# A change to a kernel

A Trainium2 kernel in raw Bass for eight cores. Each change is traced through the code before it is run; then its result is given, and at the end why.

## The inputs

From the reference program:

~~~python
D_MODEL = 1024
BATCH = 32
SEQ = 2048
DEPTH = 1
N_META = 16
D_CONV = D_MODEL
CONV_WIDTH = 3
GLA_HEADS = 4
DK = D_MODEL // 2
DV = D_MODEL
HEAD_K = DK // GLA_HEADS
HEAD_V = DV // GLA_HEADS
GATE_RANK = 16
GATE_NORMALIZER = 16.0
CHUNK = 64
EPS = 1e-6
IN_SPLITS = (D_CONV, D_CONV, D_CONV, D_CONV, DK, DK, DV, DV, GATE_RANK, GATE_RANK, D_MODEL, D_MODEL)
N_IN = sum(IN_SPLITS)
kernel_name = "hybrid_gated_shortconv_bigla_block"
def setup_inputs(seed: int = 0) -> dict:
    key = jax.random.key(seed)
    ks = jax.random.split(key, 16)
    nrm = lambda k, shape, scale: jax.random.normal(k, shape, jnp.float32) * scale
    return {
        "x": nrm(ks[0], (BATCH, SEQ, D_MODEL), 1.0),
        "meta_tokens": nrm(ks[1], (N_META, D_MODEL), 1.0),
        "norm_pre": 1.0 + nrm(ks[2], (DEPTH, D_MODEL), 0.05),
        "w_in": nrm(ks[3], (DEPTH, D_MODEL, N_IN), D_MODEL ** -0.5),
        "conv_w": nrm(ks[4], (DEPTH, CONV_WIDTH, D_CONV), CONV_WIDTH ** -0.5),
        "w_gate_fwd": nrm(ks[5], (DEPTH, GATE_RANK, DK), GATE_RANK ** -0.5),
        "b_gate_fwd": nrm(ks[6], (DEPTH, DK), 0.1),
        "w_gate_bwd": nrm(ks[7], (DEPTH, GATE_RANK, DK), GATE_RANK ** -0.5),
        "b_gate_bwd": nrm(ks[8], (DEPTH, DK), 0.1),
        "gla_norm": 1.0 + nrm(ks[9], (DEPTH, HEAD_V), 0.05),
        "w_out_conv": nrm(ks[10], (DEPTH, D_CONV, D_MODEL), D_CONV ** -0.5),
        "w_out_gla": nrm(ks[11], (DEPTH, DV, D_MODEL), DV ** -0.5),
        "w_merge_out": nrm(ks[12], (DEPTH, D_MODEL, D_MODEL), D_MODEL ** -0.5),
        "norm_post": 1.0 + nrm(ks[13], (DEPTH, D_MODEL), 0.05),
    }
~~~

## The kernel

This version passes the check below. Parts that the changes do not touch are left out, as marked.

~~~python
import numpy as np
import ml_dtypes
from contextlib import ExitStack
import concourse.bass as bass
import concourse.mybir as mybir
from concourse.bass_utils import run_bass_kernel_spmd
F32 = mybir.dt.float32
BF16 = mybir.dt.bfloat16
U16 = mybir.dt.uint16
AF = mybir.ActivationFunctionType
ALU = mybir.AluOpType
N_CORES = 8
# ... lines 13 to 15 left out
KB = 1024
# ... lines 17 to 49 left out
class Gauge:
    def __init__(self, name):
        self.name, self.waits, self.us, self.nbytes, self.func = name, [], 0.0, 0, None
    def wait_ge(self, unit, value):
        self.waits.append(unit)
    def follows(self, *unit):
        self.waits.append(unit)
    def then_inc(self, sem, n):
        return self
# ... lines 59 to 64 left out
    def transpose(self, out, in_, identity):
        return self.spend(0.056)
# ... lines 67 to 69 left out
        elif func in (AF.Silu, AF.Tanh):
# ... lines 71 to 102 left out
        self.engine, self.place, self.bank, self.before = {}, {}, {}, {}
    def add(self, unit, engines, rank):
        self.units.append((unit, engines, rank))
    def make(self, gauge_of):
        end, due, cands = {}, {}, {e: [] for e in self.order}
        after, missing, users = {}, {}, {}
# ... lines 109 to 140 left out
        for u, engines, _ in self.units:
# ... lines 142 to 222 left out
class Waiter:
    def __init__(self, e):
        self.e, self.seen = e, {}
    def wait_ge(self, sem, value):
        if self.seen.get(sem.name, 0) < value:
            self.e.wait_ge(sem, value)
            self.seen[sem.name] = value
    def follows(self, *unit):
        pass
def build_program(NB):
    nc = bass.Bass("TRN2", target_bir_lowering=False, dynamic_dma_scratch_size=2048)
    def din(name, shape, dt=F32):
        return nc.dram_tensor(name, list(shape), dt, kind="ExternalInput").ap()
# ... lines 236 to 255 left out
    REG = {}
# ... lines 257 to 260 left out
        REG[name] = sb(name, [128, size // 2], BF16)
    def at(region, off, n, dt=BF16, p=(0, 128)):
        size = 4 if dt == F32 else 2
        ap = REG[region][p[0]:p[1], off // 2:(off + n * size) // 2]
        return ap if dt == BF16 else ap.bitcast(dt)
# ... lines 266 to 268 left out
    ident = sb("ident", [128, 128], BF16)
# ... lines 270 to 283 left out
    CONST = {"gbias": (gbias[:], gbias_d), "gpre": (gpre[:], gpre_d), "ident": (ident[:], ident_d),
# ... lines 285 to 288 left out
    def onT(j, t, n):
# ... lines 290 to 316 left out
    def kin(s, h, d, a=0, n=1024):
        return at("GR", slot(s, h) + d * 2048 + a * 2, n)
# ... lines 319 to 332 left out
    def ktf(t, a, n):
        return at("KT" if t == 0 else "MT", a * 2, n)
    def ktb(t, a, n):
        return at("KT", KB + t * 512 + a * 2, n)
# ... lines 337 to 362 left out
    def sum_buf(b, hh, what, n, c, m=512):
        if what == "u" and not (b and hh):
            return at("GR", 32 * KB + "T1 T2 T3 T4".split().index(n) * 4096 + c * 1024, m)
# ... lines 366 to 368 left out
        if what == "o":
            return at("GR", off + (32 * KB if hh else 0), m) if b or not hh else at("OS", off, m)
        return at("OS" if what == "u" else "AT", off, m)
    def view(hh, what, c, s):
        if what == "u":
            return strips("uT", 2048, c, hh * 1024 + s * 512)
        if what == "o":
            return strips("onT", 2048, c, hh * 1024 + s * 512)
# ... lines 377 to 387 left out
    def part_buf(i, s):
        return at("ON" if i else "KT" if s else "TF", 0, 512, F32)
# ... lines 390 to 408 left out
    def mT(d, a, n):
        return at("GR", 16 * KB + d * 2048 + a * 2, n)
# ... lines 411 to 413 left out
    def xres(hh, il):
        i = il % NXR[hh]
        return at("ycT", i * 4096, 1024, F32) if hh else at("GR", 32 * KB + i * 4096, 1024, F32)
    def yout(hh, il):
        i = il % NY[hh]
        return at("OS", i * 4096, 1024, F32) if hh else at("GR", 40 * KB + i * 4096, 1024, F32)
# ... lines 420 to 434 left out
    LOADS = {"W1": [], "W2": [], "KT": []}
# ... lines 436 to 440 left out
        before = []
# ... lines 442 to 464 left out
    def reserve_groups(b, hh):
        for p in range(4):
            for g in range(4):
                x = group_no(g, p)
                reserve("W2", ("a", b, hh, g, p), (g, p), "a", 10 * KB if x % 2 else 0, 4096, ("s6", b, hh, g, p, "m6"), False)
                reserve("W2", ("b", b, hh, g, p), (g, p), "b", 7168 if x % 2 else 4096, 3072, ("s6", b, hh, g, p, "m3"), False)
    for b in range(NB):
# ... lines 472 to 486 left out
        for s in range(4):
            reserve("W2", ("v", b, s), ("v", s), "v", 10 * KB, 4096, ("v", b, s, 1, 3), b == 0)
# ... lines 489 to 515 left out
        return "wl", pool, LOADED[key]
    def w_whole(pool, n):
        blk, kind, off, size, _, _ = LOADS[pool][n]
        return at(pool, off, size // 2 if kind in "ab" else BLK_OFF[blk][1])
# ... lines 520 to 525 stand in the diff
        return "s6", b, hh, 2, 3, "m3"
    def y_last(b, hh):
        return "s6", b, hh, 1, 3, "m3"
    def o_last(b, hh):
        return "s6", b, hh, 3, 3, "m3"
    def half_before(b, s, h):
        return (b, s, 0) if h else (b, s - 1, 1) if s else (b - 1, 3, 1)
    def slot_free(b, s, h):
# ... lines 534 to 537 left out
        if not b:
            return [("sc", 0, 15)] if h or s else []
# ... lines 540 to 547 left out
    def banks_of(u):
        if u[0] in ("s6", "pg"):
            return 1 if u[-1] in ("m1", "m2", "m5") else 0
        return {"t7": 2, "g": 2, "mst": 1}.get(u[0], 1)
    def freed_by(u):
        k = u[0]
        if k == "s6":
            b, hh, g, p, m = u[1:]
            return {"m1": fin(b, hh, g, p, 1, 0), "m2": ("fo", b, hh, g, p, 0, 0), "m5": ("fo", b, hh, g, p, 0, 1)}[m]
# ... lines 557 to 564 stand in the diff
            return "bs", u[1], u[2], u[3], 0 if u[3] == 7 else 1
        return ({"mtr": "mev", "mlr": "mle", "mg": "mgx", "mk": "mke", "mktr": "mkt", "mv": "mve", "mst": "mse",
                 "lr": "lre", "g": "gx", "k": "ke", "q": "qe", "v": "ve", "S": "cpp", "O": "nm", "r": "rsl",
                 "cc": "cca", "cx": "cxm", "z": "zs", "cb": "cbm", "t7": "sc7"}[k],) + u[1:]
    plan = Plan(banks_of, freed_by)
    book = {"sems": None}
    def signal(u):
# ... lines 572 to 574 left out
        if k == "st" and plan.engine.get(u) == "sp":
            return "st", "d", u[2] % 4
        if k in ("ft",):
            return "ft", u[4] if u[1] else 0
        if k == "bt":
            return "bt", u[3] % 2
        if k == "ox":
            return "ox", u[3] % 2, u[4]
        if k == "wl":
            _, kind, off, _, first, _ = LOADS[u[1]][u[2]]
            return "wl", u[1], kind, off, "cast" if first else "dma"
        if k == "wb":
            _, kind, off, _, _, _ = LOADS[u[1]][u[2]]
# ... lines 588 to 595 left out
            return ("const", "tables") if u[1] in TABLES else u
        if k in ("sms", "xm"):
            return k, "sp"
# ... lines 599 to 605 stand in the diff
    NX = 18
    NTR = 16
    TABLES = ("smask", "convw", "maskb", "glag")
    DMAS = ("x", "ft", "bt", "ox", "wl", "wb", "pl", "ps", "ldx", "yst", "const", "woc", "wo", "tfi", "sms", "xm", "cwg")
    def done(*u):
        if book["sems"] is None:
            return u, 0
        return book["sems"][signal(u)], book["value"][u]
    def sig(*u):
        if book["sems"] is None:
            return None, 0
        return book["sems"][signal(u)], 16 if u[0] in DMAS or signal(u)[:2] == ("st", "d") else 1
    def halfway(engine):
        return (None, 0) if book["sems"] is None else (book["sems"]["halfway", engine], 1)
    def bank(*u):
        return bank_ap(plan.bank[u][0] if u in plan.bank else 0)
    def pair(*u):
        return psp[plan.bank[u][0] // 2 if u in plan.bank else 0]
    def bank_free(q, *u):
        for o in plan.before.get(u, ()):
            q.wait_ge(*done(*freed_by(o)))
    def tensor_program(e, q, order):
        def tokens(b, t, n):
            for i in range(t // 128, (t + n - 1) // 128 + 1):
                q.wait_ge(*done("st", b, i))
# ... lines 631 to 634 left out
        for u in order:
            kind, a = u[0], u[1:]
            bank_free(q, *u)
            if u in CHAIN:
                q.follows(*CHAIN[u])
            if kind == "stp":
                q.wait_ge(*done("sc", 0, a[0]))
                q.wait_ge(*done("const", "ident"))
                out = bank(*u).bitcast(BF16)
# ... lines 644 to 649 stand in the diff
                q.wait_ge(*done("const", "ident"))
                out = bank(*u).bitcast(BF16)
                for k in range(8):
                    last = e.transpose(out[:, k * 16:(k + 1) * 16], metau[:, k * 128:(k + 1) * 128], ident[0:16, 0:16])
# ... lines 654 to 672 left out
            elif kind == "mktr":
                q.wait_ge(*done("mkin", a[0]))
                e.transpose(bank(*u).bitcast(BF16)[0:16, 0:128], kinm, ident[:]).then_inc(*sig(*u))
# ... lines 676 to 686 left out
            elif kind == "lr":
# ... lines 688 to 690 left out
                if b:
                    q.follows("s6", b - 1, 1, 3, 3, "m7")
# ... lines 693 to 699 left out
            elif kind == "g":
# ... lines 701 to 703 left out
                if s or h:
                    q.follows("eq", *half_before(b, s, h), d)
# ... lines 706 to 710 left out
            elif kind in ("k", "q"):
# ... lines 712 to 714 left out
                if s or h:
                    q.follows(kind + "m", *half_before(b, s, h), 1)
                elif b:
                    q.follows(*((("s6", b - 1, 1, 3, 3, "m4"), o_last(b - 1, 1)) if kind == "k" else
                                (("t7", b - 1, 1, 0), ("t7", b - 1, 1, 1)))[blk])
                project(bank(*u), (kind, b, s), h * 1024 + blk * 512, 512).then_inc(*sig(*u))
            elif kind == "v":
                b, s, h, pr = a
                q.wait_ge(*done(*w_load(("v", b, s))))
                tokens(b, h * 1024 + pr * 256, 256)
                for f in slot_free(b, s, h):
                    q.follows(*f)
                if b and not s and not h:
                    q.follows("t7", b - 1, 1, 4 + pr)
                for z in range(2):
                    t = h * 1024 + (pr * 2 + z) * 128
                    for k in range(8):
                        last = e.matmul(bank(*u)[:, z * 256:(z + 1) * 256], lhsT=uT(k, t, 128), rhs=w_ap(("v", b, s), k * 256, 256),
                                        start=k == 0, stop=k == 7)
# ... lines 734 to 740 stand in the diff
                for z in range(1 if (h, pr) == (1, 3) else 2):
                    i = pr * 2 + z
                    last = e.matmul(bank(*u)[:, z * 256:(z + 1) * 256], lhsT=ktf(pr // 2 if b else 0, i % 4 * 128, 128),
                                    rhs=vbuf(s, h, i), start=True, stop=True)
                last.then_inc(*sig(*u))
            elif kind == "S":
                b, s, n = a
                h, n1 = int(n < 4), 7 - 2 * (n % 4)
                q.follows("P", b, s, 1, 3)
                if n >= 2:
                    q.follows("O", b, s, n - 2)
                for d in range(2):
                    q.wait_ge(*done("km", b, s, h, d))
                    q.wait_ge(*done("qm", b, s, h, d))
                for d in range(2):
                    for z in range(2):
                        c = (n1 - z) * 128
                        last = e.matmul(bank(*u)[:, d * 256 + z * 128:d * 256 + z * 128 + 128], lhsT=kin(s, h, d, c, 128),
                                        rhs=qin(s, h, d, c, 128), start=True, stop=True)
                last.then_inc(*sig(*u))
# ... lines 761 to 767 stand in the diff
                for z in range(1 if n == 7 else 2):
                    q.wait_ge(*done("ve", b, s, h, (n1 - z) // 2))
                    last = e.matmul(bank(*u)[:, z * 256:(z + 1) * 256], lhsT=ktb(n % 2, (1 - z) * 128, 128), rhs=vbuf(s, h, n1 - z),
                                    start=True, stop=True)
                last.then_inc(*sig(*u))
            elif kind == "O":
# ... lines 774 to 776 left out
                q.follows("Pb", b, s, n)
# ... lines 778 to 786 left out
                        q.wait_ge(*done("be", b, s, (n * 2 + z - 1) // 2, (z + 1) % 2))
                        last = e.matmul(out, lhsT=qin(s, h, 1, i * 128, 128), rhs=at("SB", (n * 2 + z) % 5 * 512, 256),
                                        start=False, stop=True)
                last.then_inc(*sig(*u))
# ... lines 791 to 797 stand in the diff
                b, hh, j, p = a
                c, n = CUTS[hh][p]
                q.wait_ge(*done(*w_load((kind, b, hh, j))))
# ... lines 801 to 808 left out
            elif kind in ("z", "cb"):
# ... lines 810 to 812 left out
                if kind == "cb":
                    q.follows("zm", b, hh, j, n)
                project(bank(*u), (kind, b, hh, j), hh * 1024 + n * 512, 512).then_inc(*sig(*u))
            elif kind == "s6":
                b, hh, g, p, m = a
                me = (b, hh, g, p)
                q.follows("P", b, 3, 1, 3)
# ... lines 820 to 830 left out
                src = "uyuo"[g]
                if what[0] == "T":
                    for c in (0, 1):
                        q.wait_ge(*done("t" + src, b, hh, c, "T1 T3 T2 T4".split().index(what)))
                elif src == "u":
                    tokens(b, hh * 1024, 1024)
                else:
                    for j in range(0, 4) if what[1] == "1" else range(4, 8):
                        n = int(what[2] == "2")
                        q.wait_ge(*(done(*conv_out(b, hh, j, n)) if src == "y" else done("rm", b, j, hh * 2 + n)))
                out = bank("s6", *me, "m2" if m == "m2" else "m5" if m in ("m5", "m3") else "m1")
                for c in range(4):
                    if what[0] == "B":
                        rhs = view(hh, src, 4 * (what[1] == "2") + c // 2 * 2, what[2] == "2")[:, c % 2, :]
                    elif what == "T3" and src != "u":
                        rhs = view(hh, src, c // 2 * 2, 1)[:, c % 2, :]
                    else:
                        rhs = sum_buf(b, hh, src, what, c)
# ... lines 849 to 892 left out
    def copy_to(e, out, in_, scale=None):
        if e is nc.scalar or e.__class__ is Gauge and e.name == "act":
            return e.activation(out=out, in_=in_, func=AF.Copy, scale=scale) if scale is not None else e.activation(out=out, in_=in_, func=AF.Copy)
        if scale is None:
            return e.tensor_copy(out=out, in_=in_)
        on_pool = e is nc.gpsimd or e.__class__ is Gauge and e.name == "pool"
        return e.tensor_scalar(out=out, in0=in_, scalar1=scale, scalar2=1.0 if on_pool else None, op0=ALU.mult,
                               op1=ALU.mult if on_pool else ALU.bypass)
    def evacuate(e, q, u):
        kind, a = u[0], u[1:]
        if kind == "st":
            _, i = a
# ... lines 905 to 910 stand in the diff
            if b:
                q.wait_ge(*done(*fin(b - 1, 1, 2, 3, 0, 1)))
            for g in range(4):
                last = copy_to(e, lr_rows(g, h), bank("lr", b, h)[32 * g:32 * g + 16, 0:512])
            last.then_inc(*sig(*u))
        elif kind in ("ke", "qe"):
# ... lines 917 to 919 left out
            if s or h:
                for d in range(2):
                    q.wait_ge(*done(me + "m", *half_before(b, s, h), d))
            elif b:
                q.wait_ge(*done(*y_last(b - 1, 1)))
                for i in (6, 7):
                    q.wait_ge(*done("st", b, i))
            out = kraw(blk * 512, 512) if me == "k" else qraw(blk * 512, 512)
            copy_to(e, out, bank(me, b, s, h, blk)[:, 0:512], None if me == "k" else 128.0 ** -0.5).then_inc(*sig(*u))
        elif kind == "ve":
            b, s, h, pr = a
            q.wait_ge(*done("v", b, s, h, pr))
            for f in slot_free(b, s, h):
                q.wait_ge(*done(*f))
            copy_to(e, vbuf(s, h, pr * 2, 512), bank("v", b, s, h, pr)[:, 0:512]).then_inc(*sig(*u))
        elif kind == "fe":
# ... lines 936 to 939 left out
            if t == 0:
                q.wait_ge(*done(*(("tfi", b, s) if b else ("mse", s))))
                copy_to(e, sf(s, h, i), tf(1)).then_inc(*sig(*u))
            else:
                q.wait_ge(*done("fs", b, s, (t - 1) // 8, (t - 1) % 8))
                q.wait_ge(*done("ek", b, s, (t - 1) // 8, 0))
                copy_to(e, sf(s, h, i), tf((t + 1) % 2), dc(s, (t - 1) // 8, 0, (t - 1) % 8)).then_inc(*sig(*u))
        elif kind == "be":
# ... lines 948 to 955 left out
            copy_to(e, at("SB", (t + 1) % 5 * 512, 256), tb((t + 1) % 2), dc(s, h, 1, n1 - z)).then_inc(*sig(*u))
        elif kind in ("tu", "ty", "to"):
            b, hh, c, n = a
            what, c2 = kind[1], 2 * c
            if n == 0 and kind == "tu":
                tokens = range(hh * 8, hh * 8 + 8)
                for i in tokens:
                    q.wait_ge(*done("st", b, i))
# ... lines 964 to 974 left out
            elif n == 0 and kind == "ty":
# ... lines 976 to 978 left out
                if hh:
                    q.wait_ge(*done(*y_last(b, 0)))
                    if b + 1 < NB:
                        for i in (6, 7):
                            q.wait_ge(*done("st", b + 1, i))
                else:
                    for d in range(2):
                        q.wait_ge(*done("qm", b, 3, 1, d))
                        q.wait_ge(*done("km", b, 3, 1, d))
            elif n == 0:
# ... lines 989 to 997 left out
                else:
                    q.wait_ge(*done("O", b, 3, 7))
                    if not b:
                        q.wait_ge(*done("sc", 0, 15))
# ... lines 1002 to 1019 left out
        elif kind == "zp":
# ... lines 1021 to 1023 left out
            q.wait_ge(*done("t2", *a))
# ... lines 1025 to 1045 left out
        elif kind in ("pc0", "pc5"):
            n, = a
            if kind == "pc0":
# ... lines 1049 to 1051 left out
                if n < 2:
                    q.wait_ge(*done("st", 0, 15))
                    q.wait_ge(*done("st", 0, 14))
                    q.wait_ge(*done("st", 0, 13))
                    q.wait_ge(*done("st", 0, 12))
                copy_to(e, prep_out(n, 2, 3), prep_raw(n, 0, 3)).then_inc(*sig(*u))
            else:
                q.wait_ge(*done("pc0", n))
                q.wait_ge(*done("pc3", n))
                copy_to(e, prep_out(n, 0, 2), prep_raw(n, 2, 2)).then_inc(*sig(*u))
# ... lines 1062 to 1068 left out
    def scalar_program(e, q, order):
        halves = []
        for u in order:
            kind, a = u[0], u[1:]
            if kind in ("sa", "msq"):
                if kind == "sa":
                    b, i = a
                    _, src, two = x_buf(b, i)
                    q.wait_ge(*done("x", b, i))
                    if b == 0:
                        q.follows("mtab")
                        if i >= 4:
                            q.wait_ge(*done("st", 0, i - 4))
                    elif i % 8 >= 2:
                        q.wait_ge(*done("st", b, i - 2))
# ... lines 1084 to 1086 left out
                else:
                    q.wait_ge(*done("xm"))
                    src, out, acc_ = metax, metau, stat_of("m", 0)[0:16, 0:1]
                e.activation(out=out, in_=src, func=AF.Square, scale=1.0 / 32.0, accum_out=acc_).then_inc(*sig(*u))
# ... lines 1091 to 1121 left out
            elif kind == "gx":
# ... lines 1123 to 1125 left out
                if s or h:
                    q.wait_ge(*done("ek", *half_before(b, s, h), d))
                    q.wait_ge(*done("eq", *half_before(b, s, h), d))
                elif b:
                    for i in (4, 5):
                        q.wait_ge(*done("sc", b, i))
# ... lines 1132 to 1137 left out
            elif kind == "ek":
# ... lines 1139 to 1146 left out
                e.activation(out=kin(s, h, d), in_=e1(d), func=AF.Exp, scale=1.0 / 16.0)
# ... lines 1148 to 1155 left out
            elif kind == "sm":
                b, s, n = a
                q.wait_ge(*done("S", b, s, n))
                pb, ps_, pn = (b, s, n - 2) if n >= 2 else (b, s - 1, n + 6) if s else (b - 1, 3, n + 6)
                if pb >= 0:
                    q.wait_ge(*done("sq", pb, ps_, pn))
# ... lines 1162 to 1174 left out
            elif kind == "rsl":
# ... lines 1176 to 1182 left out
                src = part_source(q, b, "r", j, n) if b and n >= 2 else bank("r", b, j, n)[:, 0:512]
                if not (b and n >= 2):
                    q.wait_ge(*done("r", b, j, n))
                e.activation(out=rs_buf(n % 2), in_=src, func=AF.Silu).then_inc(*sig(*u))
            elif kind == "gs":
                b, x, i, s = a
                q.wait_ge(*done("pg", b, x, {(0, 0): "m1", (0, 1): "m6", (1, 1): "m7"}[(i, s)]))
                if x:
# ... lines 1191 to 1198 stand in the diff
                    q.wait_ge(*done(*fin(b, 0, 3, 3, 0, 0)))
                e.activation(out=part_buf(i, s), in_=bank("pg", b, x, "m1"), func=AF.Copy).then_inc(*sig(*u))
            elif kind == "cca":
# ... lines 1202 to 1222 left out
            elif kind == "zs":
# ... lines 1224 to 1228 left out
                src = part_source(q, b, "z", j, n) if paired(b, hh, j) else bank("z", *a)[:, 0:512]
                if not paired(b, hh, j):
                    q.wait_ge(*done("z", *a))
                e.activation(out=szb(n), in_=src, func=AF.Silu).then_inc(*sig(*u))
# ... lines 1233 to 1238 left out
            elif kind == "th":
                b, hh, g, p, i, s = a
                me = (b, hh, g, p)
                if (i, s) == (1, 0):
                    q.wait_ge(*done("s6", *me, "m4"))
                    src = bank("s6", *me, "m1")
                else:
                    q.wait_ge(*done("fo", *a))
                    src = quarter(hh, g, i, s)
                if (i, s) in ((1, 0), (0, 1)):
                    merge_free(q, b, hh, g, p, i, s)
                e.activation(out=acc(g, i, s), in_=src, func=AF.Tanh, scale=0.5).then_inc(*sig(*u))
# ... lines 1251 to 1279 left out
    def merge_free(q, b, hh, g, p, i, s):
# ... lines 1281 to 1288 left out
        for n in range(2):
            if g < 2 and s == 0:
                q.wait_ge(*done(*conv_out(*conv_before(b, 8 + c[2], 1), n)))
            elif g < 2:
                q.wait_ge(*done("t2", *c, n))
# ... lines 1294 to 1298 left out
    def quarter_free(q, b, hh, g, p, i, s):
# ... lines 1300 to 1307 left out
        elif g in GATE:
# ... lines 1309 to 1322 left out
        elif hh:
            if s == 1 and i == 0:
                q.wait_ge(*done("P", b, 3, 1, 3))
# ... lines 1326 to 1333 stand in the diff
                if not b:
                    q.wait_ge(*done("wb", "W1", LOADED[key]))
    def vector_program(e, q, order):
        def scaled(out, in0, scalar, in1, op0, op1):
            return e.scalar_tensor_tensor(out=out, in0=in0, scalar=scalar, in1=in1, op0=op0, op1=op1)
        for u in order:
# ... lines 1340 to 1343 left out
            elif kind == "sc":
                b, i = a
                _, src, two = x_buf(b, i)
                q.wait_ge(*done("sb", b, i))
                q.wait_ge(*done("const", "gpre"))
                if b or i:
                    q.follows("sc", b if i else b - 1, i - 1 if i else 15)
                scaled(split(us_buf(b, i), two), src, stat_of("x", i)[:, 2:3], split(gpre[:], two), ALU.mult, ALU.mult).then_inc(*sig(*u))
# ... lines 1352 to 1394 left out
            elif kind in ("km", "qm"):
                b, s, h, d = a
                k = kind == "km"
# ... lines 1398 to 1400 left out
                out = (kin if k else qin)(s, h, d)
                e.tensor_tensor(out=out, in0=out, in1=kraw() if k else qraw(), op=ALU.mult).then_inc(*sig(*u))
            elif kind == "fs":
                b, s, h, i = a
                t = h * 8 + i
                add = bank("P", b, s, h, i // 2)[:, i % 2 * 256:i % 2 * 256 + 256]
                q.wait_ge(*done("P", b, s, h, i // 2))
# ... lines 1408 to 1419 left out
            elif kind == "bs":
# ... lines 1421 to 1423 left out
                add = bank("Pb", b, s, n)[:, z * 256:(z + 1) * 256]
                q.wait_ge(*done("Pb", b, s, n))
# ... lines 1426 to 1451 left out
            elif kind == "nm":
                b, s, n = a
                q.wait_ge(*done("rs", b, s, n))
# ... lines 1455 to 1462 stand in the diff
                    last = scaled(at("ON", n % 2 * KB + (1 - z) * 512, 256), bank("O", b, s, n)[:, z * 256:(z + 1) * 256],
                                  stat_of("o", n)[:, 2 + z:3 + z], glag[:], ALU.mult, ALU.mult)
                last.then_inc(*sig(*u))
            elif kind == "rm":
# ... lines 1467 to 1474 stand in the diff
                c, n = CUTS[hh][p]
                q.wait_ge(*done("cx", *a))
                q.wait_ge(*done("cca", *a))
# ... lines 1478 to 1481 left out
                if old:
                    q.wait_ge(*done("ed", *old))
                    for m in range(2):
                        q.wait_ge(*done("t2", *old, m))
# ... lines 1486 to 1489 left out
            elif kind in ("t0", "t2"):
# ... lines 1491 to 1495 left out
                else:
                    q.wait_ge(*done("t0", *a))
                scaled(tcb(n), pv(j, x + n * 512, 512), convw[:, j, x:x + 1], tcb(n), ALU.mult, ALU.add).then_inc(*sig(*u))
            elif kind == "cbm":
# ... lines 1500 to 1502 left out
                if hh and j < 2:
                    for i in (12, 13, 14, 15):
                        q.wait_ge(*done("st", b, i))
# ... lines 1506 to 1511 left out
                elif j >= 6:
                    for i in range(8, 16):
                        q.wait_ge(*done("st", 0, i))
                e.tensor_tensor(out=yc(hh, j, n * 512, 512), in0=bank("cb", *a)[:, 0:512], in1=tcb(n), op=ALU.mult).then_inc(*sig(*u))
            elif kind == "gf":
# ... lines 1517 to 1519 left out
                src = bank("pg", b, x, "m2" if (i, s) == (0, 0) else "m5")
                e.tensor_tensor(out=part_buf(i, s), in0=src, in1=part_buf(i, s), op=ALU.add).then_inc(*sig(*u))
            elif kind == "fo":
# ... lines 1523 to 1526 left out
                src = bank("s6", *me, "m2" if (i, s) == (0, 0) else "m5")
                e.tensor_tensor(out=quarter(hh, g, i, s), in0=src, in1=quarter(hh, g, i, s), op=ALU.add).then_inc(*sig(*u))
            elif kind == "si":
                b, hh, g, p, i, s = a
                me = (b, hh, g, p)
                if (i, s) == (1, 0):
                    q.wait_ge(*done("s6", *me, "m4"))
                    src = bank("s6", *me, "m1")
                else:
                    q.wait_ge(*done("fo", *a))
                    src = quarter(hh, g, i, s)
                q.wait_ge(*done("th", b, hh, g - 1, p, i, s))
                scaled(acc(g, i, s), acc(g, i, s), 1.0, src, ALU.add, ALU.mult).then_inc(*sig(*u))
# ... lines 1540 to 1551 left out
    def gpsimd_program(e, q, order):
# ... lines 1553 to 1559 left out
        for u in order:
# ... lines 1561 to 1563 left out
            elif kind == "cwg":
                q.follows("wl", "W2", LOADED["cc", 0, 0, 0])
# ... lines 1566 to 1572 left out
            elif kind == "woc":
                d, = a
                q.follows("z", 0, 0, d, 1)
# ... lines 1576 to 1596 left out
            elif kind == "ed":
# ... lines 1598 to 1602 left out
                if old:
                    for m in range(2):
                        q.wait_ge(*done("t2", *old, m))
# ... lines 1606 to 1614 left out
            elif kind == "zm":
                b, hh, j, n = a
                q.wait_ge(*done("t2", *a))
# ... lines 1618 to 1650 left out
    def sync_program(e, q, order):
        for u in order:
            kind, a = u[0], u[1:]
            if kind == "const":
                dst, src = CONST[a[0]]
# ... lines 1656 to 1659 left out
                e.dma_start(out=dst, in_=src).then_inc(*sig(*u))
# ... lines 1661 to 1663 left out
            elif kind == "x":
                b, i = a
                n, dst, two = x_buf(b, i)
                src = x_d[b, i * 128:(i + 1) * 128, :]
# ... lines 1668 to 1673 left out
                elif x_before(b, i) is not None:
                    q.wait_ge(*done("sc", b, x_before(b, i)))
# ... lines 1676 to 1678 left out
                e.dma_start(out=dst, in_=split(src, two)).then_inc(*sig(*u))
            elif kind == "st":
                b, i = a
                q.wait_ge(*done("sc", b, i))
# ... lines 1683 to 1686 left out
            elif kind == "wl":
# ... lines 1688 to 1704 left out
                else:
                    q.wait_ge(*done("wb", *FIRST[blk]))
                    if pool == "KT":
                        q.wait_ge(*done("P", n + 1, 3, 1, 3))
                        q.wait_ge(*done("Pb", n + 1, 3, 7))
# ... lines 1710 to 1718 left out
            elif kind == "wo":
# ... lines 1720 to 1723 left out
                if b:
                    q.follows(*(("cx", b, 1, 2, 1), ("pg", b, 0, "m1"), ("pg", b, 0, "m6"), ("pg", b, 1, "m1"))[z])
                e.dma_start(out=at("GR", z * 4096, 2048), in_=wsrc(wsc_d, ("wo", 0))[:, z * 2048:(z + 1) * 2048]).then_inc(*sig(*u))
            elif kind == "pl":
# ... lines 1728 to 1731 left out
                else:
                    q.follows("z", 0, 0, 0, 1)
# ... lines 1734 to 1754 left out
            elif kind == "ft":
                b, s, h, g = a
                q.wait_ge(*done("km", b, s, h, 0))
                old = half_before(b, s, h)
                if not b and g:
                    q.wait_ge(*done("P", b, s, h, 1))
                elif old[0] >= 0:
                    q.wait_ge(*done("P", *old, 2 * g + 1 if b and old[0] else 3))
                if b and not s and not h:
                    q.wait_ge(*done(*fin(b - 1, 1, 3, 3, 0, 1)))
                dst = ktf(g if b else 0, 0, 512)
                e.dma_start(out=dst.rearrange("p (c t) -> p c t", t=128), in_=kin(s, h, 0, g * 512, 512), transpose=True).then_inc(*sig(*u))
            elif kind == "bt":
                b, s, n = a
                h, n0 = int(n < 4), 6 - 2 * (n % 4)
                q.wait_ge(*done("km", b, s, h, 1))
                pb, ps_, pn = (b, s, n - 2) if n >= 2 else (b, s - 1, n + 6) if s else (b - 1, 3, n + 6)
                if pb >= 0:
                    q.wait_ge(*done("Pb", pb, ps_, pn))
                if b and not s and n < 2:
                    q.wait_ge(*done(*fin(b - 1, 1, 3, 3, 0, 1)))
                q.follows("P", b, s, 1, 3)
                e.dma_start(out=ktb(n % 2, 0, 256).rearrange("p (c t) -> p c t", t=128), in_=kin(s, h, 1, n0 * 128, 256),
                            transpose=True).then_inc(*sig(*u))
            elif kind == "ox":
                b, s, n, z = a
                q.wait_ge(*done("nm", b, s, n))
                q.wait_ge(*done("sc", b, 15))
# ... lines 1783 to 1785 left out
                full = REG["onT"][:, :].rearrange("p (k t) -> p k t", t=2048)
                e.dma_start(out=full[:, s * 2:s * 2 + 2, t:t + 128], in_=at("ON", n % 2 * KB + z * 512, 256), transpose=True).then_inc(*sig(*u))
# ... lines 1788 to 1807 left out
    PE, ACT, DVE, POOL, SP = ("pe",), ("act",), ("dve",), ("pool",), ("sp",)
    AD, VP, AVP = ("act", "dve"), ("dve", "pool"), ("act", "dve", "pool")
    (R_META, R_FT, R_BT, R_OX, R_O, R_EV, R_B, R_NM, R_RS, R_T7, R_SUM, R_CONV, R_X, R_F2, R_F1, R_PREP, R_D1, R_D2) = range(18)
    R_LOAD = R_META
    CHAIN = {}
    dense = [("st", 0, 7)]
    def add(engines, rank, *u):
        plan.add(u, engines, rank)
    def add_stage0(b):
        for i in range(16):
            add(SP, R_X, "x", b, i)
            add(ACT, R_X, "sa", b, i)
            add(POOL, R_X, "sb", b, i)
            add(DVE, R_X, "sc", b, i)
            if b or i >= NTR:
                add(SP, R_X, "st", b, i)
            else:
                add(PE, R_X, "stp", i)
                add(AD, R_EV, "st", b, i)
    def add_meta():
# ... lines 1828 to 1830 left out
        add(PE, R_META, "mtr")
        add(DVE, R_META, "mev")
        add(PE, R_META, "mlr")
        add(ACT, R_META, "mle")
        for s in range(4):
            add(PE, R_META, "mg", s)
# ... lines 1837 to 1840 left out
            add(PE, R_META, "mk", s)
            add(DVE, R_META, "mke", s)
            add(DVE, R_META, "mkin", s)
            add(PE, R_META, "mktr", s)
            add(DVE, R_META, "mkt", s)
            add(PE, R_META, "mv", s)
            add(ACT, R_META, "mve", s)
            add(PE, R_META, "mst", s)
            add(DVE, R_META, "mse", s)
            add(SP, R_META, "sms", s)
    def add_heads(b):
        for s in range(4):
            for h in range(2):
                if not s:
                    add(PE, R_D1, "lr", b, h)
                    add(AD, R_EV, "lre", b, h)
                for d in range(2):
                    add(PE, R_F1, "g", b, s, h, d)
# ... lines 1859 to 1862 left out
                for d in range(2):
                    add(ACT, R_F1, "ek", b, s, h, d)
                    add(DVE, R_F1, "km", b, s, h, d)
# ... lines 1866 to 1868 left out
                for k in ("k", "q"):
                    for blk in range(2):
                        add(PE, R_D1, k, b, s, h, blk)
                        add(AD, R_EV, k + "e", b, s, h, blk)
                for pr in range(4):
                    add(PE, R_D1, "v", b, s, h, pr)
                    add(AD, R_EV, "ve", b, s, h, pr)
# ... lines 1876 to 1882 stand in the diff
                        add(AVP if b else AD, R_F2, "fe", b, s, h, i)
                        if (h, i) != (1, 7):
                            add(DVE, R_F2, "fs", b, s, h, i)
            for n in range(8):
# ... lines 1887 to 1893 stand in the diff
                    add(AVP if b else AD, R_B, "be", b, s, n, z)
                add(PE, R_O, "O", b, s, n)
# ... lines 1896 to 1903 stand in the diff
            add(ACT, R_CONV, "t1", b, hh, j, n)
            add(DVE, R_CONV, "t0", b, hh, j, n)
            add(DVE, R_CONV, "t2", b, hh, j, n)
# ... lines 1907 to 1909 left out
    def add_dense(rank, u):
        kind = u[0]
        add(PE, rank, *u)
# ... lines 1913 to 1927 left out
        elif kind == "t7":
            b, hh, il = u[1:]
            add(SP, R_T7, "ldx", b, hh, il)
# ... lines 1931 to 1934 left out
            add(SP, R_T7, "yst", b, hh, il)
# ... lines 1936 to 1948 left out
    def add_stage6(b, hh):
# ... lines 1950 to 1955 left out
        for c in range(2):
            for n in range(4):
                add(VP, R_SUM, "to", b, hh, c, n)
# ... lines 1959 to 2037 left out
    add(SP, R_META, "x", 0, 0)
    add(SP, R_META, "const", "gpre")
    add(SP, R_META, "const", "ident")
    add(SP, R_META, "const", "gbias")
    add(POOL, R_META, "cst")
    add(ACT, R_META, "mtab")
    add(SP, R_META, "xm")
    add(POOL, R_META, "cwg")
    for c in ("smask", "convw", "maskb", "glag", "gpost"):
        add(SP, R_X, "const", c)
    add(DVE, R_META, "ngb")
    add_stage0(0)
    plan.units = [v for i, v in enumerate(plan.units) if v[0] != ("x", 0, 0) or not i]
    add_meta()
    for pool in ("W1", "W2", "KT"):
        for n, (_, _, _, _, first, _) in enumerate(LOADS[pool]):
            add(POOL if first else SP, R_LOAD, "wl", pool, n)
            if first:
                add(SP, R_LOAD, "wb", pool, n)
    for n in range(32):
        add(SP, R_PREP, "pl", n)
# ... lines 2059 to 2096 left out
    for engine in ("pe", "act", "dve", "pool", "sp"):
# ... lines 2098 to 2108 left out
    sems = {s: es.enter_context(nc.semaphore("s_" + "_".join(str(x) for x in s))) for s in names}
    book["sems"], book["value"] = sems, value
    with nc.Block() as block:
        @block.tensor
        def _(e):
            tensor_program(e, Waiter(e), plan.order["pe"])
        @block.scalar
        def _(e):
            scalar_program(e, Waiter(e), plan.order["act"])
        @block.vector
        def _(e):
            vector_program(e, Waiter(e), plan.order["dve"])
        @block.gpsimd
        def _(e):
            gpsimd_program(e, Waiter(e), plan.order["pool"])
        @block.sync
        def _(e):
# ... lines 2126 to 2198 left out
~~~

## The check

Each version is built for the chip and then run in the instruction-level simulator with its race detector on. The run must end, and the outputs must be finite and agree with the reference within bounds. A version can fail by a data race, a semaphore race, a deadlock, NaN or inf, wrong values, a read of memory that it has not written, or a refusal by the build. The simulator fills memory that was never written with NaN and refuses most reads of bytes that still belong to an earlier tile.

## Change 1, to the kernel above

~~~diff
--- before.py
+++ after.py
@@ -520,6 +520,12 @@
     FIRST = {LOADS[p][n][0]: (p, n) for p in ("W1", "W2") for n in range(len(LOADS[p])) if LOADS[p][n][4]}
     AFTER_QUARTERS = {LOADED[key]: b for b in range(NB) for key in
                       ((("cc", b, 1, 3), ("cx", b, 1, 3)) if b else (("k", 1, 0), ("q", 1, 0)) if NB > 1 else ())}
+    TURNED = ("ox", "bt", "ft")
+    TURN = {"stp": "st", "oxp": "oxe", "btp": "bte", "ftp": "fte"}
+    def turn(k, b, *a):
+        if not b and k in TURNED:
+            return [(k + "e", b) + a]
+        return [("ox", b) + a + (z,) for z in range(2)] if k == "ox" else [(k, b) + a]
     def fin(b, hh, g, p, i, s):
         return ("th" if g in GATE else "si", b, hh, g, p, i, s)
     def u_last(b, hh):
@@ -557,8 +563,8 @@
         if k == "pg":
             b, x, m = u[1:]
             return {"m1": part_use(b, x, 1, 0), "m2": ("gf", b, x, 0, 0), "m5": ("gf", b, x, 0, 1)}[m]
-        if k == "stp":
-            return "st", 0, u[1]
+        if k in TURN:
+            return (TURN[k],) + (u[1:] if k != "stp" else (0,) + u[1:])
         if k == "P":
             return "fs", u[1], u[2], u[3], 2 * u[4] + (0 if u[3:] == (1, 3) else 1)
         if k == "Pb":
@@ -599,7 +605,8 @@
         if k[0] == "m":
             return "meta", plan.engine.get(u)
         return {"pc0": "pc", "pc1": "pc", "pc2": "pc", "pc3": "pc", "pc4": "pc", "pc5": "pc", "ad": "merge", "ad7": "merge", "tu": "sums", "ty": "sums",
-                "to": "sums", "t0": "taps", "t2": "taps"}.get(k, k), plan.engine.get(u)
+                "to": "sums", "t0": "taps", "t2": "taps", "st": "turned", "stp": "turn",
+                "oxp": "turn", "btp": "turn", "ftp": "turn", "oxe": "turned", "bte": "turned", "fte": "turned"}.get(k, k), plan.engine.get(u)
     EARLY = {("W1", LOADED["q", 0, 0]): 0, ("W1", LOADED["k", 0, 0]): 1, ("W2", LOADED["cc", 0, 0, 0]): 2,
              ("W2", LOADED["cx", 0, 0, 0]): 3, ("W1", LOADED["lr", 0, 0]): 4, ("W2", LOADED["v", 0, 0]): 5,
              ("W2", LOADED["z", 0, 0, 0]): 6, ("W2", LOADED["cc", 0, 0, 1]): 7, ("W2", LOADED["cx", 0, 0, 1]): 7}
@@ -644,6 +651,32 @@
                 us = us_buf(0, a[0])
                 for k in range(8):
                     last = e.transpose(out[:, k * 128:(k + 1) * 128], us[:, k * 128:(k + 1) * 128], ident[:])
+                last.then_inc(*sig(*u))
+            elif kind == "oxp":
+                _, s, n = a
+                q.wait_ge(*done("nm", 0, s, n))
+                out = bank(*u).bitcast(BF16)
+                for z in range(2):
+                    for c in range(2):
+                        last = e.transpose(out[:, c * 256 + z * 128:c * 256 + z * 128 + 128],
+                                           at("ON", n % 2 * KB + z * 512 + c * 256, 128), ident[:])
+                last.then_inc(*sig(*u))
+            elif kind in ("btp", "ftp"):
+                out = bank(*u).bitcast(BF16)
+                if kind == "btp":
+                    _, s, n = a
+                    q.wait_ge(*done("km", 0, s, int(n < 4), 1))
+                    q.follows("P", 0, s, 1, 3)
+                    if n > 1 or s:
+                        q.follows("Pb", 0, s if n > 1 else s - 1, (n - 2) % 8)
+                else:
+                    _, s, h, g = a
+                    q.wait_ge(*done("km", 0, s, h, 0))
+                    if g or h or s:
+                        q.follows("P", 0, *((s, h) if g else half_before(0, s, h)[1:]), 1 if g else 3)
+                for c in range(2 if kind == "btp" else 4):
+                    src = kin(s, int(n < 4), 1, (6 - 2 * (n % 4) + c) * 128, 128) if kind == "btp" else kin(s, h, 0, (g * 4 + c) * 128, 128)
+                    last = e.transpose(out[:, c * 128:(c + 1) * 128], src, ident[:])
                 last.then_inc(*sig(*u))
             elif kind == "mtr":
                 q.wait_ge(*done("msc"))
@@ -734,7 +767,7 @@
                 last.then_inc(*sig(*u))
             elif kind == "P":
                 b, s, h, pr = a
-                q.wait_ge(*done("ft", b, s, h, pr // 2))
+                q.wait_ge(*done(*turn("ft", b, s, h, pr // 2)[0]))
                 q.wait_ge(*done("ve", b, s, h, pr))
                 if h or pr > 1:
                     q.follows("fs", b, s, h if pr > 1 else 0, (2 * pr - 3) % 8)
@@ -761,7 +794,7 @@
             elif kind == "Pb":
                 b, s, n = a
                 h, n1 = int(n < 4), 7 - 2 * (n % 4)
-                q.wait_ge(*done("bt", b, s, n))
+                q.wait_ge(*done(*turn("bt", b, s, n)[0]))
                 q.follows("S", b, s, n)
                 if n:
                     q.follows("O", b, s, n - 1)
@@ -791,7 +824,7 @@
             elif kind == "r":
                 b, j, n = a
                 q.wait_ge(*done(*w_load(("r", b, j))))
-                q.follows("ox", b, j // 2, 7, 1)
+                q.follows(*turn("ox", b, j // 2, 7)[-1])
                 tokens(b, n * 512, 512)
                 project(bank(*u), ("r", b, j), n * 512, 512).then_inc(*sig(*u))
             elif kind in ("cc", "cx"):
@@ -905,6 +938,28 @@
             q.wait_ge(*done("stp", i))
             dst = REG["uT"][:, :].rearrange("p (k t) -> p k t", k=8)[:, :, i * 128:(i + 1) * 128]
             copy_to(e, dst, bank("stp", i).bitcast(BF16)[:, 0:1024].rearrange("p (k t) -> p k t", k=8)).then_inc(*sig(*u))
+        elif kind == "oxe":
+            _, s, n = a
+            q.wait_ge(*done("oxp", *a))
+            q.wait_ge(*done("sc", 0, 15))
+            t = int(n < 4) * 1024 + (6 - 2 * (n % 4)) * 128
+            full = REG["onT"][:, :].rearrange("p (k t) -> p k t", t=2048)
+            copy_to(e, full[:, s * 2:s * 2 + 2, t:t + 256],
+                    bank("oxp", *a).bitcast(BF16)[:, 0:512].rearrange("p (k t) -> p k t", k=2)).then_inc(*sig(*u))
+        elif kind == "bte":
+            _, s, n = a
+            q.wait_ge(*done("btp", *a))
+            if n > 1 or s:
+                q.wait_ge(*done("Pb", 0, s if n > 1 else s - 1, (n - 2) % 8))
+            copy_to(e, ktb(n % 2, 0, 256), bank("btp", *a).bitcast(BF16)[:, 0:256]).then_inc(*sig(*u))
+        elif kind == "fte":
+            _, s, h, g = a
+            q.wait_ge(*done("ftp", *a))
+            if g:
+                q.wait_ge(*done("P", 0, s, h, 1))
+            elif h or s:
+                q.wait_ge(*done("P", *half_before(0, s, h), 3))
+            copy_to(e, ktf(0, 0, 512), bank("ftp", *a).bitcast(BF16)[:, 0:512]).then_inc(*sig(*u))
         elif kind == "lre":
             b, h = a
             q.wait_ge(*done("lr", b, h))
@@ -1191,8 +1246,8 @@
                     q.wait_ge(*done(*part_use(b, x - 1, i, s)))
                 elif i:
                     for n in (6, 7):
-                        for z in range(2):
-                            q.wait_ge(*done("ox", b, 3, n, z))
+                        for w in turn("ox", b, 3, n):
+                            q.wait_ge(*done(*w))
                 elif s:
                     q.wait_ge(*done("cx", b, 1, 2, 1))
                 else:
@@ -1326,8 +1381,8 @@
                 q.wait_ge(*done("Pb", b, 3, 7))
             else:
                 for n in (6, 7):
-                    for z in range(2):
-                        q.wait_ge(*done("ox", b, 3, n, z))
+                    for w in turn("ox", b, 3, n):
+                        q.wait_ge(*done(*w))
         else:
             for key in (("q", b, 2), ("k", b, 3)):
                 q.wait_ge(*done(*key, 1, 1))
@@ -1455,8 +1510,8 @@
                 q.wait_ge(*done("const", "glag"))
                 pb, ps_, pn = (b, s, n - 2) if n >= 2 else (b, s - 1, n + 6) if s else (b - 1, 3, n + 6)
                 if pb >= 0:
-                    for z in range(2):
-                        q.wait_ge(*done("ox", pb, ps_, pn, z))
+                    for w in turn("ox", pb, ps_, pn) if pb or "ox" not in TURNED else [("oxp", 0, ps_, pn)]:
+                        q.wait_ge(*done(*w))
                 if s == 0 and n < 2 and b:
                     q.wait_ge(*done(*fin(b - 1, 1, 3, 3, 1, 1)))
                 for z in range(2):
@@ -1467,8 +1522,8 @@
                 b, j, n = a
                 q.wait_ge(*done("rsl", *a))
                 for i in (0, 1, 2, 3):
-                    for z in range(2):
-                        q.wait_ge(*done("ox", b, j // 2, i + (0 if n >= 2 else 4), z))
+                    for w in turn("ox", b, j // 2, i + (0 if n >= 2 else 4)):
+                        q.wait_ge(*done(*w))
                 e.tensor_tensor(out=onT(j, n * 512, 512), in0=onT(j, n * 512, 512), in1=rs_buf(n % 2), op=ALU.mult).then_inc(*sig(*u))
             elif kind == "cxm":
                 b, hh, j, p = a
@@ -1876,7 +1931,11 @@
                 if not h and b:
                     add(SP, R_FT, "tfi", b, s)
                 for g in range(2):
-                    add(SP, R_FT, "ft", b, s, h, g)
+                    if not b and "ft" in TURNED:
+                        add(PE, R_FT, "ftp", b, s, h, g)
+                        add(AD, R_FT, "fte", b, s, h, g)
+                    else:
+                        add(SP, R_FT, "ft", b, s, h, g)
                 for pr in range(4):
                     add(PE, R_F2, "P", b, s, h, pr)
                     for i in (2 * pr, 2 * pr + 1):
@@ -1887,7 +1946,11 @@
                 add(PE, R_B, "S", b, s, n)
                 add(ACT, R_B, "sm", b, s, n)
                 add(DVE, R_B, "cpp", b, s, n)
-                add(SP, R_BT, "bt", b, s, n)
+                if not b and "bt" in TURNED:
+                    add(PE, R_BT, "btp", b, s, n)
+                    add(AD, R_BT, "bte", b, s, n)
+                else:
+                    add(SP, R_BT, "bt", b, s, n)
                 add(PE, R_B, "Pb", b, s, n)
                 for z in range(1 if n == 7 else 2):
                     add(DVE, R_B, "bs", b, s, n, z)
@@ -1896,8 +1959,12 @@
                 add(ACT, R_O, "sq", b, s, n)
                 add(POOL, R_RS, "rs", b, s, n)
                 add(DVE, R_NM, "nm", b, s, n)
-                for z in range(2):
-                    add(SP, R_OX, "ox", b, s, n, z)
+                if not b and "ox" in TURNED:
+                    add(PE, R_OX, "oxp", b, s, n)
+                    add(AD, R_OX, "oxe", b, s, n)
+                else:
+                    for z in range(2):
+                        add(SP, R_OX, "ox", b, s, n, z)
     def add_conv(b, hh, j):
         add(POOL, R_CONV, "ed", b, hh, j)
         for n in range(2):
~~~

### Trace

1. The hunks, in order.
- `TURNED`, `TURN`, `turn()`: for batch 0, `ox`, `bt`, `ft` map to `oxe`, `bte`, `fte`.
- `freed_by`: frees the banks of `stp`, `oxp`, `btp`, `ftp`.
- `signal`: merges `st`/`oxe`/`bte`/`fte` into "turned" and `stp`/`oxp`/`btp`/`ftp` into "turn", per engine.
- `tensor_program`: new TensorE transposes; `P`, `Pb`, `r` use new names.
- `evacuate`: `oxe` writes onT, `bte` writes KT from 1 KB up, `fte` writes KT bytes 0 to 1023.
- `gs`, `quarter_free`, `nm`, `rm`: their waits on `ox` are renamed.
- `add_heads`: batch 0 registers PE and ACT/DVE units instead of SP DMAs.

2. Names and arity. `add(PE, R_OX, "oxp", b, s, n)` gives `("oxp", 0, s, n)`. `freed_by` returns `(TURN[k],) + u[1:]`, so `("oxe", 0, s, n)`, which is registered. For `("stp", i)` the result is `("st", 0, i)`, as before. `turn("ox", 0, 3, 7)` is `[("oxe", 0, 3, 7)]`, and `turn("ox", 1, 3, 7)` gives the two `z` units. `turn("ft", 0, s, h, g)[0]` is `("fte", 0, s, h, g)`. In the program, `_, s, n = a` unpacks three entries and `_, s, h, g = a` four. All agree.

3. Semaphores. Can one wait be met by a different increment? "turn" is incremented by PE alone: at most 16 + 32 + 32 + 16 = 96 times. "turned" carries the engine name, so ACT and DVE have separate counters, each raised by one in-order engine. The Trainium skill's tensor page says MATMULs complete in program order, and ScalarE and VectorE queues are strict FIFO, so a count identifies a unit. For `b >= 1`, `st` is on SP and returns earlier with `"st", "d", u[2] % 4`. None of the new kinds is in `DMAS`, so `sig` gives 1 for each. No mixed counter appears.

4. The `ox` geometry. `nm` writes `n % 2 * KB + (1 - z) * 512`, so offset 0 holds the lower chunk and 512 the higher. Take n = 0: `t = 1024 + 6*128 = 1792`; chunks 6 and 7 of half 1. `oxp` reads `z*512 + c*256`, 128 bf16 each, and writes column `c*256 + z*128`. The PSUM row is then [c][256 tokens]; `oxe` copies it to rows `s*2 + c`, tokens 1792 to 2047. For n = 3, t = 1024; for n = 7, t = 0. The output is 512 bf16, 1024 bytes, inside one 2 KB bank. The bitcast bf16 transpose form matches `stp`, with every pair an aligned word.

5. ON reuse. Does `nm` of n = 2 overwrite ON while `oxp` of n = 0 reads it? It waits on `[("oxp", 0, ps_, pn)]`, and after `oxp` only PSUM holds the data, so waiting for the transpose suffices. At b = 1, s = 0, n = 0 the predecessor is `("oxp", 0, 3, 6)`, which exists; at pb = 1 the two DMAs are named again. `gs` waits on the two DMAs, and `quarter_free`, in batch 0, on the later `oxe`, which itself waits on `oxp`.

6. onT. `rm` waits for four `oxe` units covering its 1024-token half, n 4 to 7 for the lower half and 0 to 3 for the upper. `r` uses `follows`, a planning hint only (`Waiter.follows` is `pass`), and writes its own bank, so nothing depends on it for data. `oxe` keeps `done("sc", 0, 15)`. Could onT bytes still be read as raw x by `stp`? The half's projections already waited on the `st` units through `tokens`, and by `nm` the PE has passed them.

7. `bt`. For n = 0: h = 1, chunks 6 and 7. `btp` writes c = 0 for chunk 6 and c = 1 for 7; `Pb` reads `(1 - z) * 128` with vbuf `n1 - z`, n1 = 7: z = 0 pairs column 128 with chunk 7. Correct. `bte` overwrites `ktb(n % 2)` after `Pb(n - 2)`: n = 2 waits on Pb 0; s = 1, n = 0 gives `(0 - 2) % 8 = 6` of strip 0; s = 1, n = 1 gives 7. These match the DMA's formula. s = 0, n = 0 and 1 have no predecessor, also as the DMA had.

8. `ft`. g = 0 covers chunks 0 to 3, g = 1 chunks 4 to 7, both into `ktf(0, 0, 512)`. `P` reads `ktf(0, i % 4 * 128)` with i = 2·pr + z, so pr = 0, 1 use g = 0. `fte` with g = 1 waits on `P(…, 1)`; with g = 0 and h = 1 on `P(0, s, 0, 3)`; with s = 1, h = 0 on `P(0, 0, 1, 3)`. The very first has only `ftp`, behind km: the same ordering as the removed DMA. At b = 1, the surviving `ft` waits on `P(0, 3, 1, 3)`. The write of KT by ACT and DVE alternately is chained through P.

9. Sources read on PE. `btp` and `ftp` wait on `km`, which produces `kin`. Does a later rewrite of `kin` respect the new reads? The guards of `ek` are left out; but P and Pb come after the transposes on the same in-order PE and depend on them, so any guard that protected the DMA through P or Pb protects the transposes too. `ident` has no new wait: `stp` waited on it earlier on PE, and km depends on those tokens.

10. Deadlock. Can a transpose hold a bank while its evacuation waits for a PE unit queued behind it? `bte` waits on `Pb(n - 2)`; `btp` carries `follows` for it, so the planner has it ahead on PE. `ftp` follows the very P that `fte` waits on. `oxe` waits on `sc 0 15`, long done. `P` waits on `fte`, whose `ftp` needs only km and earlier P. No cycle emerges.

11. Legality. PSUM is read by ACT or DVE only (`AD`), never Pool. Output is SBUF bf16, and the PSUM reads are aligned. Whether both engine programs route the new kinds to `evacuate` is in lines left out.

12. Weighing. No fault was found in printed code. The riskiest new access is the `fte` overwrite of the single batch-0 KT buffer, closed by `q.wait_ge(*done("P", 0, s, h, 1))` and the `half_before` wait. The remaining risk sits in unprinted guards that name the old units. The forecast is a pass.

Verdict before the run: it passes the check (chance of passing: 82 in 100).

### Result

The version passed the check.

## Why change 1 passed

A near version failed with a data race:

~~~text
PsumBankConflict: PSUM bank conflict (core 0): Activation READ(ps0) and the earlier PE WRITE(ps0) both use PSUM bank 0, partitions 0-31, and nothing orders them: the earlier instruction is PE instruction #7192 and engine Activation is only synchronized with PE instructions through #7176.
Prior Instruction I-8858 :  PE Matmult out=[dt.float32@ps0_set:[[1024, 128], [1, 512]]] in=[dt.bfloat16@sb_uT_set+15872:[[16384, 128], [1, 512]], dt.bfloat16@sb_W1_set+1920:[[3072, 128], [1, 128]]] start_tensor_calc=False stop_tensor_calc=True tile_size=(128, 128) tile_position=(0, 0)  update:S[s_cx_pe]++1
[cut]
~~~

From that version to this one:

~~~diff
--- before.py
+++ after.py
@@ -1247,6 +1247,6 @@
                 elif i:
                     for n in (6, 7):
-                        for x in turn("ox", b, 3, n):
-                            q.wait_ge(*done(*x))
+                        for w in turn("ox", b, 3, n):
+                            q.wait_ge(*done(*w))
                 elif s:
                     q.wait_ge(*done("cx", b, 1, 2, 1))
@@ -1382,6 +1382,6 @@
             else:
                 for n in (6, 7):
-                    for x in turn("ox", b, 3, n):
-                        q.wait_ge(*done(*x))
+                    for w in turn("ox", b, 3, n):
+                        q.wait_ge(*done(*w))
         else:
             for key in (("q", b, 2), ("k", b, 3)):
@@ -1511,6 +1511,6 @@
                 pb, ps_, pn = (b, s, n - 2) if n >= 2 else (b, s - 1, n + 6) if s else (b - 1, 3, n + 6)
                 if pb >= 0:
-                    for x in turn("ox", pb, ps_, pn) if pb or "ox" not in TURNED else [("oxp", 0, ps_, pn)]:
-                        q.wait_ge(*done(*x))
+                    for w in turn("ox", pb, ps_, pn) if pb or "ox" not in TURNED else [("oxp", 0, ps_, pn)]:
+                        q.wait_ge(*done(*w))
                 if s == 0 and n < 2 and b:
                     q.wait_ge(*done(*fin(b - 1, 1, 3, 3, 1, 1)))
@@ -1523,6 +1523,6 @@
                 q.wait_ge(*done("rsl", *a))
                 for i in (0, 1, 2, 3):
-                    for x in turn("ox", b, j // 2, i + (0 if n >= 2 else 4)):
-                        q.wait_ge(*done(*x))
+                    for w in turn("ox", b, j // 2, i + (0 if n >= 2 else 4)):
+                        q.wait_ge(*done(*w))
                 e.tensor_tensor(out=onT(j, n * 512, 512), in0=onT(j, n * 512, 512), in1=rs_buf(n % 2), op=ALU.mult).then_inc(*sig(*u))
             elif kind == "cxm":
~~~

The easiest place to break is the Activation unit `gs`. It unpacks `b, x, i, s = a`, and after its waits it reads `bank("pg", b, x, "m1")`. In the branch `elif i:` the new loop runs between the two, so its variable must not be `x`. `for w in turn("ox", b, 3, n):` leaves `x` as unpacked.

The near version wrote `for x in turn(...)`. After the loop `x` was a tuple such as `("ox", 1, 3, 7, 1)`, so the key was not in `plan.bank`. The code of `bank`, `bank_ap(plan.bank[u][0] if u in plan.bank else 0)`, then silently gave bank 0. The unit had waited for its own `pg` unit, not for whatever TensorE was writing in bank 0. The message fits: Activation READ(ps0) against PE instruction #7192, a Matmult that updates `s_cx_pe`, with Activation synchronized only through #7176. The reading instruction is cut, but the two versions differ only in the loops' variable, so the fault must come from a later use of `x`. Of the four loops only the one in `gs` stands in `scalar_program` itself: `nm` and `rm` stand in `vector_program`, and in `quarter_free` the name is local to that function. The Activation read is therefore that of `gs`.

The other three renamed loops have no printed use of `x` after them in their units. The deciding rule is the code's fallback to bank 0; that unordered use of one bank is a conflict comes from the message and the Trainium skill's PSUM page.

The trace in hindsight. The forecast was right. No step decided the case: step 5 comes nearest, checking which units `gs` waits on, but no step looks at the loop variable or at the later `bank("pg", b, x, "m1")`. The trace passed the version without closing the real risk.

Step 10 is false in "needs only km and earlier P": every TensorE unit first runs `bank_free(q, *u)`, which waits until earlier users of its bank are evacuated. The counts hold: 16 + 32 + 32 + 16 = 96.

Step 9 rested on left-out guards of `ek`, step 11 on left-out routing to `evacuate`, and step 6 on the unprinted placement of the raw x bytes and of `us_buf`. Step 6 also misnames what `stp` reads: the code has `us = us_buf(0, a[0])`, which `sc` writes, not raw x. The pass settles these for the simulated build only; a chip is not run.

To carry over. When a loop is added inside a branch of a long unit, check that its variable does not reuse a name unpacked earlier and read afterwards, above all where a lookup falls back to a default bank instead of failing.
